# Two-layer hybrid network: Hyena convolution, mLSTM and latent attention with feed-forward

A Trainium2 kernel in Tile, and a series of changes to it. Each change is traced through the code, then its result is given.

The kernel keeps 768 tokens, 512 latent and 256 context, as eight feature slices of 128 partitions and carries them through a Hyena and mLSTM layer, an attention layer, feed-forward blocks and a final norm. Most large matmuls take operands that `split` has divided into a rounded high part and a remainder, and `mm3` and `gemm` add three products of these parts in PSUM. Weights stream through the sync queue into the two-buffered tags `raw`, `wh` and `wl`, while larger activations live in numbered single-buffer slots that successive tiles reuse. PSUM is fully shared out: two `g` tiles of two banks, three `m` tiles and one `a` tile make eight banks. Semaphores are generated from the recorded accesses to each tile, and a slot passes to its next tile when the last access to the present one is done.

## The inputs

The reference program's inputs, by name, type and shape:

~~~text
x: float32 [1, 512, 1024]
c: float32 [1, 1024]
ctx: float32 [1, 256, 1024]
c_ctx: float32 [1024]
ada_w_0: float32 [1024, 6144]
ada_b_0: float32 [6144]
norm_mix_0: float32 [1024]
norm_ffn_0: float32 [1024]
w_in_0: float32 [1024, 3600]
hy_conv_w: float32 [3, 1536]
hy_conv_b: float32 [1536]
hy_fw1: float32 [33, 64]
hy_fb1: float32 [64]
hy_fw2: float32 [64, 64]
hy_fb2: float32 [64]
hy_fw3: float32 [64, 1024]
hy_freq: float32 [64]
hy_bias: float32 [512]
ml_conv_w: float32 [3, 1024]
ml_gate_b: float32 [16]
ml_norm_g: float32 [512]
w_out_0: float32 [1024, 1024]
ffn_up_0: float32 [1024, 5632]
ffn_conv_w_0: float32 [3, 2816]
ffn_conv_b_0: float32 [2816]
ffn_down_0: float32 [2816, 1024]
ada_w_1: float32 [1024, 6144]
ada_b_1: float32 [6144]
norm_mix_1: float32 [1024]
norm_ffn_1: float32 [1024]
mla_w_down: float32 [1024, 704]
mla_q_norm: float32 [384]
mla_kv_norm: float32 [256]
mla_w_uq: float32 [384, 1536]
mla_w_ukv: float32 [256, 2048]
mla_w_o: float32 [1024, 1024]
ffn_up_1: float32 [1024, 5632]
ffn_conv_w_1: float32 [3, 2816]
ffn_conv_b_1: float32 [2816]
ffn_down_1: float32 [2816, 1024]
final_norm: float32 [1024]
~~~

## The kernel

This version passes the check below. Parts that the changes do not touch are left out, as marked.

~~~python
import math
from contextlib import ExitStack
import concourse.bass as bass
import concourse.tile as tile
from concourse import mybir
from concourse._compat import with_exitstack
F32 = mybir.dt.float32
F32R = mybir.dt.float32r
I32 = mybir.dt.int32
AF = mybir.ActivationFunctionType
ALU = mybir.AluOpType
AX = mybir.AxisListType
PSUM = bass.MemoryType.PSUM
DRAM = bass.MemoryType.DRAM
P = 128
NL, NC, T = 512, 256, 768
D = 1024
KD = D // P
FF = 2816
NF = FF // P
EPS = 1e-6
Q_SCALE = 128 ** -0.5
MLA_SCALE = 192 ** -0.5
MAGIC = 12582912.0
NEG = -1.0e30
ALL = ((0, NL), (NL, NC))
LAT = ((0, NL),)
HALF = ((0, NC), (NC, NC))
CTX = ((NL, NC),)
THIRD = HALF + CTX
VEC = [
# ... lines 32 to 37 left out
VOFF, NV = {}, 0
# ... lines 39 to 41 left out
GROUPS = (8, 8, 6)
NCST = 3 * P + 20
@with_exitstack
def hybrid_kernel(ctx: ExitStack, tc: tile.TileContext, A, out, dbg=None):
    nc = tc.nc
    pe, act, dve, pool, sync = nc.tensor, nc.scalar, nc.vector, nc.gpsimd, nc.sync
    cp = ctx.enter_context(tc.tile_pool(name="cp", bufs=1))
    sp = ctx.enter_context(tc.tile_pool(name="sp", bufs=2))
    wp = ctx.enter_context(tc.tile_pool(name="wp", bufs=2))
    ap = ctx.enter_context(tc.tile_pool(name="ap", bufs=2))
    tp = ctx.enter_context(tc.tile_pool(name="tp", bufs=5))
    sl = ctx.enter_context(tc.tile_pool(name="sl", bufs=1))
    pg = ctx.enter_context(tc.tile_pool(name="pg", bufs=2, space=PSUM))
    pm = ctx.enter_context(tc.tile_pool(name="pm", bufs=3, space=PSUM))
    pa = ctx.enter_context(tc.tile_pool(name="pa", bufs=1, space=PSUM))
    dp = ctx.enter_context(tc.tile_pool(name="dp", bufs=1, space=DRAM))
    count = [0]
    def nm(s):
        count[0] += 1
        return f"{s}_{count[0]}"
    def temp(n=T, dt=F32):
        return tp.tile([P, n], dt, tag="t", name=nm("t"))
    def temp2(n=T, dt=F32):
        return tp.tile([P, n], dt, tag="u", name=nm("u"), bufs=4)
    def slot(i, shape, dt=F32):
        return sl.tile(shape, dt, tag=f"s{i}", name=nm("s"))
    def gtile():
        return pg.tile([P, 1024], F32, tag="g", name=nm("g"))
    def mtile():
        return pm.tile([P, 512], F32, tag="m", name=nm("m"))
    def atile():
        return pa.tile([P, 512], F32, tag="a", name=nm("a"))
    def f32(t):
        return t.bitcast(F32)
    def tt(o, a, b, op):
        return dve.tensor_tensor(o, a, b, op=op)
    def stt(o, a, s, b, op0, op1):
        return dve.scalar_tensor_tensor(o, a, s, b, op0=op0, op1=op1)
    def split(h, l, src, eng=dve):
        act.copy(h, src)
        eng.tensor_tensor(l, src, f32(h), op=ALU.subtract)
    def mm3(o, s, m, start, stop):
        pe.matmul(o, s[0], m[0], start=start, stop=False)
        pe.matmul(o, s[0], m[1], start=False, stop=False)
        pe.matmul(o, s[1], m[0], start=False, stop=stop)
    def load_w(src, n, raw=None, eng=dve, hold=None):
        if raw is None:
            raw = wp.tile([P, 1024], F32, tag="raw", name=nm("raw"))
            sync.dma_start(raw[:, :n], src)
        if hold:
            h, l = (slot(i, [P, 1024], F32R) for i in hold)
        else:
            h = wp.tile([P, 1024], F32R, tag="wh", name=nm("wh"))
            l = wp.tile([P, 1024], F32R, tag="wl", name=nm("wl"))
        split(h[:, :n], l[:, :n], raw[:, :n], eng)
        return h, l
    def load_wk(src, nk, eng=dve, hold=None):
        h, l = load_w(src.rearrange("p k m -> p (k m)"), nk * P, eng=eng, hold=hold)
        return tuple(t[:, : nk * P].rearrange("p (k m) -> p k m", m=P) for t in (h, l))
    def gemm(ps, w, mv, rng, k0=0, ks=None, first=True, last=True):
        ks = range(len(mv)) if ks is None else ks
        for k in ks:
            for i, (a, b) in enumerate(((0, 0), (0, 1), (1, 0))):
                for r, (lo, n) in enumerate(rng):
                    pe.matmul(
                        ps[r][:, :n] if type(ps) is list else ps[:, lo:lo + n], w[a][:, k - k0, :], mv[k][b][:, lo:lo + n],
                        start=first and k == ks[0] and i == 0,
                        stop=last and k == ks[-1] and i == 2,
                    )
# ... lines 111 to 117 left out
    vecs = cp.tile([P, NV], F32, name="vecs")
    sync.dma_start(vecs, A["vecs"])
    cT = cp.tile([P, KD, 2], F32, name="cT")
    sync.dma_start(cT, A["cT"])
    def vec(name):
        o, c = VOFF[name]
        return vecs[:, o:o + c]
    hs_z = [ap.tile([P, 512], F32, tag="acc", name=nm("acc"))[:, :n] for _, n in ALL]
# ... lines 126 to 134 left out
    cst = cp.tile([P, NCST], F32, name="cst")
# ... lines 136 to 138 left out
    identR = cp.tile([P, P], F32R, name="identR")
    dve.tensor_copy(identR, ident)
    ones = cp.tile([P, 2], F32, name="ones")
    dve.memset(ones, 1.0)
    x = []
    def load_x(slots):
        for i in range(len(slots)):
            s = slot(slots[i], [P, 2, T])
            k = len(x)
            sync.dma_start(s, A["xT"][:, k:k + 2, :])
            x.extend([s[:, 0, :], s[:, 1, :]])
# ... lines 150 to 163 left out
    def norm_acc(acc, xa, first, eng=dve):
        if first:
            act.activation(acc, xa, AF.Square)
        else:
            sq = temp()[:, :xa.shape[1]]
            act.activation(sq, xa, AF.Square)
            eng.tensor_tensor(acc, acc, sq, op=ALU.add)
    def norm_scale(acc, n, dim, mid=None):
        nt = n // P
        ps = mtile()
        for i in range(nt):
            pe.matmul(ps[:, i:i + 1], acc[:, i * P:(i + 1) * P], ones[:, 0:1], start=True, stop=True)
        ms = sp.tile([P, 6], F32, tag="n1", name=nm("ms"))[:, :nt]
        y = sp.tile([P, 6], F32, tag="n2", name=nm("y"))[:, :nt]
        t = sp.tile([P, 6], F32, tag="n3", name=nm("nt"))[:, :nt]
        dve.tensor_scalar(ms, ps[:, :nt], 1.0 / dim, EPS, op0=ALU.mult, op1=ALU.add)
        rsqrt(y, ms, t)
        if mid:
            mid()
        g = [mtile() for _ in range((nt + 3) // 4)]
        for i in range(nt):
            o = g[i // 4][:, i % 4 * P:(i % 4 + 1) * P]
            pe.matmul(o, y[:, i:i + 1].to_broadcast([P, P]), ident, start=True, stop=True)
        return g
    def norm_apply(xa, g, a, b, dst, rng, eng=dve):
        n = sum(r[1] for r in rng)
        t = temp()
# ... lines 191 to 194 left out
        for i, (lo, m) in enumerate(rng):
            s = slice(lo, lo + m)
            if b is None:
                act.activation(h[:, s], t[:, s], AF.Copy, scale=a[i])
                stt(l[:, s], t[:, s], a[i], f32(h[:, s]), ALU.mult, ALU.subtract)
            else:
                act.activation(h[:, s], t[:, s], AF.Identity, scale=a[i], bias=b[i])
                pool.tensor_scalar(f[:, s], t[:, s], a[i], b[i], op0=ALU.mult, op1=ALU.add)
        if b is not None:
            eng.tensor_tensor(l[:, :n], f[:, :n], f32(h[:, :n]), op=ALU.subtract)
    if dbg:
        dbg(nc, 'modulation')
    sc = cp.tile([P, KD, 2], F32, name="sc")
    act.activation(sc, cT, AF.Silu)
    mods = [cp.tile([P, 48, 2], F32, name=f"mod{i}") for i in range(2)]
    def ada_store(layer, chunk, ps, nc_):
        bias = vec(f"ada_b_{layer}")[:, 4 * chunk:4 * chunk + 4].unsqueeze(2).to_broadcast([P, 4, nc_])
        o = mods[layer][:, 4 * chunk:4 * chunk + 4, 0:nc_]
        tt(o, ps[:, :4 * nc_].rearrange("p (m c) -> p m c", c=nc_), bias, ALU.add)
    def ada_raw():
        return ap.tile([P, 1024], F32, tag="ada", name=nm("ada"))
    scs = cp.tile([P, KD, 4], F32R, name="scs")
    split(scs[:, :, 0:2], scs[:, :, 2:4], sc)
    comb = cst[0:4, 3 * P:3 * P + 2]
    def ada_pe(layer, ch, fast):
        y = mtile()
        nr = 4 if fast else 2
        for u in range(4):
            n = (4 * ch + u) % 10
            raw = slot(4 + n, [P, 1024]) if n < 8 else ada_raw()
            sync.dma_start(raw, A[f"ada_{layer}"][ch, u])
            w = load_w(None, 1024, raw) if fast else [raw]
            for kk in range(2):
                k = 2 * u + kk
                for i in range(len(w)):
                    pe.matmul(y[0:nr, :], (scs if fast else sc)[:, k, :], w[i][:, kk * 512:(kk + 1) * 512],
                              start=k == 0 and i == 0, stop=k == 7 and i == len(w) - 1)
        ys = temp()[:, :512]
        act.copy(ys[0:nr, :], y[0:nr, :])
        ps = atile()
        for m in range(4):
            pe.matmul(ps[:, 2 * m:2 * m + 2], ys[0:nr, m * P:(m + 1) * P], comb[0:nr, :], start=True, stop=True)
        ada_store(layer, ch, ps, 2)
    fill = []
    def step():
        while fill:
            try:
                next(fill[0])
                return
            except StopIteration:
                fill.pop(0)
    def ada_dve(layer, chunks, nc_):
        for ch in chunks:
            accs = [ap.tile([P, 512], F32, tag="acc", name=nm("acc")) for _ in range(nc_)]
            for u in range(4):
                raw = ada_raw()
                sync.dma_start(raw, A[f"ada_{layer}"][ch, u])
                for kk in range(2):
                    k = 2 * u + kk
                    r = raw[:, kk * 512:(kk + 1) * 512]
                    for c in range(nc_):
                        if k == 0:
# ... lines 257 to 266 left out
    def mod_ab(layer, which, gain, n=2):
        m = mods[layer][:, :, 0:n]
        a = cp.tile([P, KD, 2], F32, name=nm("A"))
# ... lines 270 to 273 left out
    def gate(layer, which, k, c):
        return mods[layer][:, (2 + 3 * which) * KD + k, c:c + 1]
    def cols(a, k):
        return [a[:, k, c:c + 1] for c in range(a.shape[2])]
    def norm_seg(xs, acc, a, b, dst, seg):
        lo, n = seg
        c = slice(int(lo >= NL), int(lo >= NL) + 1)
        s = slice(lo, lo + n)
        g = norm_scale(part(acc, lo, n), n, D)
        def apply():
            for k in range(KD):
                norm_apply(xs[k][:, s], g, [a[:, k, c]], [b[:, k, c]], [t[:, s] for t in dst[k]], ((0, n),), pool if k % 4 == 3 else dve)
# ... lines 286 to 294 left out
    kd = dp.tile([6, P, 1536], F32, name="kd")
# ... lines 296 to 310 left out
    def filter_mlp():
        sin_layer(hs_w3[:33, 1024:1088], 33, "hy_fb1")
        sin_layer(hs_w3[:64, 1088:1152], 64, "hy_fb2")
    ks, kv = [], []
    def filters(lo, hi):
        for i in range(lo, hi):
            g = gtile()
            for c in range(2):
                pe.matmul(g[:, c * 512:(c + 1) * 512], hs_z[i // 4][:64, i % 4 * P:(i % 4 + 1) * P], hs_w3[:64, c * 512:(c + 1) * 512],
                          start=True, stop=True)
            e = temp2()[:, :512]
            act.activation(e, hs_b[:, 0:512], AF.Exp, scale=vec("tneg")[:, i:i + 1])
            hf, hb = temp2()[:, :512], e
            stt(hf, e, 0.05, g[:, 0:512], ALU.add, ALU.mult)
            stt(hb, e, 0.05, g[:, 512:1024], ALU.add, ALU.mult)
            if i % 3 == 0:
                kv[:] = [slot(12 + 4 * (i // 3) + n, [P, 3, 512], F32R) for n in range(4)]
            s, s2 = [kv[n][:, i % 3, :] for n in (0, 1)], [kv[n][:, i % 3, :] for n in (2, 3)]
            ke, ko = temp2()[:, :512], temp2()[:, :512]
            if i in (0, 4):
                pool.memset(hb[0:1, :], 0.0)
            tt(ke, hf, hb, ALU.add)
            tt(ko, hf, hb, ALU.subtract)
            if i in (0, 4):
                tt(ke[0:1, :], ke[0:1, :], hs_b[0:1, 512:1024], ALU.add)
            for (h_, l_), v_ in ((s, ke), (s2, ko)):
                act.copy(h_, v_)
                pool.tensor_tensor(l_, v_, f32(h_), op=ALU.subtract)
            ks.append((s, s2))
    def filter_spectra():
        for seg in range(2):
            nt = 4 - 2 * seg
            kt = ks[4 * seg:4 * seg + nt]
            for j in range(nt):
                w = load_wk(A["dft_f%d" % seg][j], 2 * nt)
                g = gtile()
                for part in range(2):
                    for t in range(nt):
                        wi = part * nt + t
                        mm3(g[:, part * 512:(part + 1) * 512], (w[0][:, wi, :], w[1][:, wi, :]), kt[t][part],
                            t == 0, t == nt - 1)
                kr, ki = temp2()[:, :512], temp2()[:, :512]
                act.copy(kr, g[:, 0:512])
                act.copy(ki, g[:, 512:1024])
                o = kd[4 * seg + j].rearrange("p (a b) -> p a b", b=512)
                sync.dma_start(o[:, 0, :], kr)
                if j == 0:
                    ny = mtile()
                    for t in range(nt):
                        mm3(ny[0:2, :], (w[0][:, nt + t, 0:2], w[1][:, nt + t, 0:2]), kt[t][0], t == 0, t == nt - 1)
                    kb = temp2()[:, :512]
                    pool.tensor_scalar(kb, kr, 1.0, None, op0=ALU.mult)
                    act.copy(kb[0:1, :], ny[0:1, :])
                    pool.memset(ki[0:1, :], 0.0)
                    kr = kb
                sync.dma_start(o[:, 1, :], ki)
                sync.dma_start(o[:, 2, :], kr)
    filter_mlp()
    ada_pe(0, 0, False)
    acc = temp()
    for i in range(2):
        load_x([2 * i, 2 * i + 1])
        for k in range(4 * i, 4 * i + 4):
            norm_acc(acc, x[k], k == 0)
    ada_pe(0, 1, True)
    ada_pe(0, 2, False)
    g_first = norm_scale(acc, T, D, lambda: ada_pe(0, 3, False))
    filters(0, 4)
    if dbg:
        dbg(nc, 'layer 0: norm, input projection')
    w_first = [load_wk(A["w_in"][j], KD) for j in (8, 4)]
    a, b = mod_ab(0, 0, "norm_mix_0")
    h = new_h(range(4, 12))
    for k in range(KD):
        norm_apply(x[k], g_first, cols(a, k), cols(b, k), h[k], ALL)
    def conv(ps, w, bias, dst, rng):
        for r, (lo, n) in enumerate(rng):
            d, s = dst[:, lo:lo + n], ps[r][:, :n] if type(ps) is list else ps[:, lo:lo + n]
            if bias is None:
                act.activation(d, s, AF.Copy, scale=w[:, 1:2])
            else:
                act.activation(d, s, AF.Identity, scale=w[:, 1:2], bias=bias)
            stt(d[:, 1:], s[:, :n - 1], w[:, 0:1], d[:, 1:], ALU.mult, ALU.add)
            stt(d[:, :n - 1], s[:, 1:], w[:, 2:3], d[:, :n - 1], ALU.mult, ALU.add)
    hcw = vec("hy_conv_w").rearrange("p (j w) -> p j w", w=3)
    hcb = vec("hy_conv_b")
    mcw = vec("ml_conv_w").rearrange("p (j w) -> p j w", w=3)
    x0d = dp.tile([4, P, T], F32, name="x0d")
    yhd = dp.tile([4, P, T], F32, name="yhd")
    sgd = dp.tile([4, P, T], F32, name="sgd")
    win = A["w_in"]
    gs = [slot(i, [P, 2, T]) for i in range(2)]
    fill.append(ada_dve(0, range(4, 10), 2))
    for j in range(4):
        wv, wx = w_first if j == 0 else [load_wk(win[n + j], KD) for n in (8, 4)]
        gv = gtile()
        gx = gtile() if j else [atile(), mtile()]
        if j == 0:
            gemm_pair(gv, wv, gx, wx, h, ALL)
        else:
            gemm(gv, wv, h, ALL)
            gemm(gx, wx, h, ALL)
        vt, xt = (ada_raw() for _ in range(2)) if j == 0 else (temp(), temp())
        vt, xt = vt[:, :T], xt[:, :T]
        conv(gv, hcw[:, 8 + j, :], hcb[:, 8 + j:9 + j], vt, ALL)
        conv(gx, hcw[:, 4 + j, :], hcb[:, 4 + j:5 + j], xt, ALL)
        pool.tensor_tensor(vt, vt, xt, op=ALU.mult)
        for lo, n in ALL:
            m, d = n // 2, gs[j // 2][:, j % 2, :]
            a_, b_ = vt[:, lo:lo + m], vt[:, lo + m:lo + n][:, ::-1]
            pool.tensor_tensor(d[:, lo:lo + m], a_, b_, op=ALU.add)
            pool.tensor_tensor(d[:, lo + m:lo + n], a_, b_, op=ALU.subtract)
        if j == 0:
            filters(4, 6)
            filter_spectra()
        for _ in range(2):
            step()
    scr = slot(20, [P, T + 6 * P + 16])
    pick = scr[:48, T + 6 * P:]
    tt(pick, ident[:48, 0:16], ident[:48, 32:48], ALU.add)
    wg = slot(21, [P, KD, 48], F32R)
    raw = ada_raw()[:, :KD * 16]
    sync.dma_start(raw, A["w_g"])
    pool.memset(f32(wg), 0.0)
    split(wg[:, :, 0:16], wg[:, :, 32:48], raw.rearrange("p (k m) -> p k m", m=16))
    gT = []
    for i in range(6):
        ps = mtile()
        for j in range(4):
            pe.transpose(ps[:, j * P:(j + 1) * P], gs[j // 2][:, j % 2, i * P:(i + 1) * P], ident)
        if i % 3 == 0:
            gh, gl = (slot(n + 10 * (i // 3), [P, 3, 512], F32R) for n in (2, 3))
        o = (gh[:, i % 3, :], gl[:, i % 3, :])
        split(o[0], o[1], ps)
        gT.append(o)
    for j in range(4):
        w = load_wk(win[j], KD)
        g = gtile()
        gemm(g, w, h, ALL)
        t = temp()
        conv(g, hcw[:, j, :], hcb[:, j:j + 1], t, ALL)
        sync.dma_start(x0d[j], t)
        for _ in range(1):
            step()
    if dbg:
        dbg(nc, 'hyena long convolution')
    def load_d(src, n, dst):
        raw = wp.tile([P, 1024], F32, tag="raw", name=nm("raw"))
        sync.dma_start(raw[:, :n], src)
        w = dst[:, 0, :n], dst[:, 1, :n]
        split(*w, raw[:, :n])
        return w
    def load_iv(src):
        return load_d(src, 512, ap.tile([P, 2, 512], F32R, tag="ada", name=nm("ada")))
    def spectrum(seg, j):
        nt = 2 - seg
        n = 4 * seg + j
        odd = int(j >= nt)
        gt = gT[4 * seg:4 * seg + 2 * nt]
        kk = slot(14 + n % 2, [P, 3, 512])
        sync.dma_start(kk.rearrange("p a b -> p (a b)"), kd[n])
        w = load_d(A["dft_x%d" % seg][j].rearrange("p k m -> p (k m)"), 2 * nt * P, slot(21 * (n % 2), [P, 2, 512], F32R))
        w = [t.rearrange("p (k m) -> p k m", m=P) for t in w]
        if seg:
            pr, pi = mtile(), mtile()
        else:
            g = gtile()
            pr, pi = g[:, 0:512], g[:, 512:1024]
        for part, ps in ((0, pr), (1, pi)):
            for t in range(nt):
                wi = part * nt + t
                mm3(ps, (w[0][:, wi, :], w[1][:, wi, :]), gt[(part ^ odd) * nt + t], t == 0, t == nt - 1)
        u1, u2, u3, u4 = (temp2()[:, :512] for _ in range(4))
        yr, yi = slot(16 + n % 2, [P, 2, 512], F32R), slot(18 + n % 2, [P, 2, 512], F32R)
        tt(u1, pr, kk[:, 0, :], ALU.mult)
        tt(u3, pr, kk[:, 1, :], ALU.mult)
        tt(u2, pi, kk[:, 1, :], ALU.mult)
        tt(u4, pi, kk[:, 2, :], ALU.mult)
        pool.tensor_tensor(u1, u1, u2, op=ALU.subtract)
        split(yr[:, 0, :], yr[:, 1, :], u1, pool)
        pool.tensor_tensor(u3, u3, u4, op=ALU.add)
        split(yi[:, 0, :], yi[:, 1, :], u3, pool)
        return yr, yi
    def out_gate(hd):
        w = load_wk(win[20 + hd], KD)
        g = gtile()
        gemm(g, w, h, ALL)
        t = temp()
        act.activation(t, g[:, :T], AF.Sigmoid)
        act.activation(t, t, AF.Copy, scale=vec("ml_norm_g")[:, hd:hd + 1])
        sync.dma_start(sgd[hd], t)
    def inverse(j, c, ys, y, iv, w, first, last, half=None):
        for part in range(2):
            d = ys
            if half is not None:
                d = ys[:, (part ^ half) * w:(part ^ half) * w + w]
            mv = tuple(v[:, part * w:(part + 1) * w] for v in iv)
            o = slice(c * P, (c + 1) * P)
            mm3(d, (y[part][:, 0, o], y[part][:, 1, o]), mv, first and part == 0, last and part == 1)
    gw = cp.tile([P, 8, 64], F32, name="gw")
    bb = cp.tile([P, 2, 64], F32, name="bb")
    ga, cm, mprev, rl = (cp.tile([P, 64], F32, name=nm("gv")) for _ in range(4))
    grR = cp.tile([P, 16], F32R, name="grR")
    maskR = cp.tile([P, 2, P], F32R, name="maskR")
    ex = cp.tile([P, 4, 64], F32, name="ex")
    wst, wss, dec, emt = (ex[:, i, :] for i in range(4))
    rrs = slot(1, [P, 2, 512], F32R)
    def gates():
        gg = gtile()
        for k in range(KD):
            for i in range(2):
                for lo, n in ALL:
                    pe.matmul(gg[:48, lo:lo + n], wg[:, k, :], h[k][i][:, lo:lo + n],
                              start=k == 0 and i == 0, stop=k == KD - 1 and i == 1)
        gsb = scr[:, 0:T]
        act.copy(gsb[:48, :], gg[:48, :T])
        yield
        ps = gtile()
        gps = ps[:, :96].rearrange("p (i c) -> p i c", c=16)
        for i in range(6):
            pe.matmul(gps[:, i, :], gsb[:48, i * P:(i + 1) * P], pick, start=True, stop=True)
        ig, fg, e1, e2, s2, lf, amax, rr = (gw[:, i, :] for i in range(8))
        gb = vec("ml_gate_b")
        for o, off in ((ig, 0), (fg, 4)):
            dve.memset(o, 20.0 if off else 0.0)
            v = o.rearrange("p (d s) -> p d s", d=2)[:, :, :24].rearrange("p d (j c) -> p d j c", c=4)
            def bc(b, n):
                return gb[:, b:b + 4].unsqueeze(1).to_broadcast([P, n, 4])
            tt(v[:, 0, 0:2, :], gps[:, 4:6, off:off + 4], bc(off, 2), ALU.add)
            tt(v[:, 0, 2:6, :], gps[:, 0:4, off:off + 4], bc(off, 4), ALU.add)
            tt(v[:, 1, :, :], gps[:, ::-1, 8 + off:12 + off], bc(8 + off, 6), ALU.add)
        dve.tensor_scalar(e1, fg, -1.0, None, op0=ALU.mult)
        tt(e1, e1, fg, ALU.min)
# ... lines 544 to 549 left out
        for c in (13, 11, 9, 7, 5, 3):
            stt(e2, e2, 1.0 / c, s2, ALU.add, ALU.mult)
        stt(e2, e2, 1.0, e1, ALU.add, ALU.mult)
        dve.tensor_scalar(fg, fg, 0.0, None, op0=ALU.min)
        stt(lf, e2, -2.0, fg, ALU.mult, ALU.add)
        yield
        ps = gtile()
        for d in range(2):
            pe.matmul(ps[:, d * 32:d * 32 + 32], tri[d], lf[:, d * 32:d * 32 + 32], start=True, stop=True)
# ... lines 559 to 579 left out
        def stp(t, j):
            return t.rearrange("p (d s) -> p d s", d=2)[:, :, 4 * j:4 * j + 4]
# ... lines 582 to 586 left out
        yield
        ps = gtile()
        pe.transpose(ps[:64, :P], rr, ident)
        hm = scr[:64, T + 2 * P:T + 6 * P]
        sync.dma_start(hm, A["headmask"])
        hm3 = hm.rearrange("p (h t) -> p h t", t=P)
        stt(hm3, hm3, -1.0, ps[:64, :P].unsqueeze(1).to_broadcast([64, 4, P]), ALU.mult, ALU.mult)
        split(rrs[:64, 0, :], rrs[:64, 1, :], hm)
        dve.tensor_copy(grR[:64, :], grp)
        mk = scr[:, 0:2 * P]
        sync.dma_start(mk, A["cst"][:, NCST:])
        dve.tensor_copy(maskR, mk.rearrange("p (d t) -> p d t", d=2))
        tt(ex[:, 0, :], mprev, rr, ALU.subtract)
        tt(ex[:, 1, :], ga, rl, ALU.subtract)
        tt(ex[:, 2, :], mprev, rl, ALU.subtract)
        stt(ex[:, 3, :], bb[:, 0, :], -1.0, rr, ALU.mult, ALU.subtract)
        act.activation(ex, ex, AF.Exp)
        yield
    gate_ = gates()
    yc = [spectrum(1, 0)]
    next(gate_)
    yc.append(spectrum(1, 1))
    out_gate(0)
    next(gate_)
    yl = [spectrum(0, 0)]
    g0 = gtile()
    iv = [load_iv(A["dft_i1"][j]) for j in range(2)]
    for c in range(4):
        ys = g0[:, c * NC:(c + 1) * NC]
        for j in range(2):
            inverse(j, c, ys, yc[j], iv[j], NC, j == 0, j == 1)
        xt = temp()[:, :NC]
        sync.dma_start(xt, x0d[c][:, NL:])
        tt(xt, xt, ys, ALU.mult)
        sync.dma_start(yhd[c][:, NL:], xt)
    ysl = [mtile(), mtile(), mtile(), atile()]
    for j in range(4):
        if j < 3:
            yl.append(spectrum(0, j + 1))
            if j < 2:
                out_gate(j + 1)
        next(gate_)
        iv = load_iv(A["dft_i0"][j])
        for c in range(4):
            inverse(j, c, ysl[c], yl[j], iv, NC, j == 0, j == 3, j // 2)
    next(gate_)
    for c in range(4):
        t, xt = temp2()[:, :NL], temp()[:, :NL]
        sync.dma_start(xt, x0d[c][:, :NL])
        act.copy(t, ysl[c])
        y = temp2()[:, :NL]
        pool.tensor_tensor(y[:, :NC], t[:, :NC], t[:, NC:], op=ALU.add)
        pool.tensor_tensor(y[:, NC:][:, ::-1], t[:, :NC], t[:, NC:], op=ALU.subtract)
        pool.tensor_tensor(y, y, xt, op=ALU.mult)
        sync.dma_start(yhd[c][:, :NL], y)
    if dbg:
        dbg(nc, 'mLSTM inputs')
    g0, g1, m0, m1 = gtile(), gtile(), mtile(), mtile()
    vps = [g0[:, 0:512], g0[:, 512:], g1[:, 0:512], g1[:, 512:], m0, m1]
    for u in range(4):
        w = load_w(A["w_v"][u], 1024)
        order = [(kk, i) for kk in range(2) for i in range(6)] if u < 3 else [(kk, i) for i in range(6) for kk in range(2)]
        for kk, i in order:
            k = 2 * u + kk
            mm3(vps[i], tuple(hh[:, i * P:(i + 1) * P] for hh in h[k]),
                tuple(t[:, kk * 512:(kk + 1) * 512] for t in w), k == 0, k == KD - 1)
        for _ in range(2 if u < 2 else 1):
            step()
    V1 = []
    for s in range(2):
        v = slot(20 + s, [P, 3, 4, P + 1])
        pool.memset(v[:, :, :, P:], 1.0)
        for i in range(3):
            src = vps[3 * s + i].rearrange("p (h d) -> p h d", d=P)
            if i % 2:
                dve.tensor_copy(v[:, i, :, :P], src)
            else:
                act.copy(v[:, i, :, :P], src)
            V1.append(v[:, i, :, :])
    S = [slot(i, [P, 3, 4, P]) for i in (14, 15)]
    kt = [slot(i, [P, 3, 4, P]) for i in (16, 17)]
    qsl = [slot(i, [P, 2, T]) for i in (2, 3)]
    qs = [qsl[hd // 2][:, hd % 2, :] for hd in range(4)]
    for hd in range(4):
        wq = load_wk(win[12 + hd], KD)
        g = gtile()
        gemm(g, wq, h, ALL)
        t = temp()
        conv(g, mcw[:, hd, :], None, t, ALL)
        act.activation(t, t, AF.Silu)
        act.activation(qs[hd], t, AF.Copy, scale=Q_SCALE)
        for _ in range(2):
            step()
        wk = load_wk(win[16 + hd], KD)
        g = gtile()
        gemm(g, wk, h, ALL)
        t = temp()
        conv(g, mcw[:, 4 + hd, :], None, t, ALL)
        act.activation(t, t, AF.Silu)
        if hd == 3:
            out_gate(3)
        for s in range(2):
            m0, m1 = mtile(), mtile()
            for i in range(3):
                c = slice((3 * s + i) * P, (3 * s + i + 1) * P)
                o = slice(i * P, (i + 1) * P)
                pe.matmul(m0[:, o], t[:, c], qs[hd][:, c], start=True, stop=True)
                pe.transpose(m1[:, o], t[:, c], ident)
            act.copy(S[s][:, :, hd, :], m0[:, :3 * P].rearrange("p (i t) -> p i t", t=P))
            dve.tensor_copy(kt[s][:, :, hd, :], m1[:, :3 * P].rearrange("p (i t) -> p i t", t=P))
        step()
    if dbg:
        dbg(nc, 'mLSTM recurrence')
    order = ((4, 5, 0, 1, 2, 3), (5, 4, 3, 2, 1, 0))
    hsl = [slot(i, [P, 3, 4, P]) for i in (18, 19)]
    hsum = [hsl[i // 3][:, i % 3, :, :] for i in range(6)]
# ... lines 703 to 706 left out
    def finish(i):
        hi = hsum[i]
        ss = sp.tile([P, 4], F32, tag="o1", name=nm("ss"))
        y = sp.tile([P, 4], F32, tag="o2", name=nm("oy"))
        t = sp.tile([P, 4], F32, tag="o3", name=nm("ot"))
        tr = temp()[:, :512].rearrange("p (h d) -> p h d", d=P)
        for hd in range(4):
            act.activation(tr[:, hd, :], hi[:, hd, :], AF.Square, accum_out=ss[:, hd:hd + 1])
        dve.tensor_scalar(ss, ss, 1.0 / P, EPS, op0=ALU.mult, op1=ALU.add)
        rsqrt(y, ss, t)
        tt(tr, hi, y.unsqueeze(2).to_broadcast([P, 4, P]), ALU.mult)
        def rest():
            ps = mtile()
            for hd in range(4):
                pe.transpose(ps[:, hd * P:(hd + 1) * P], tr[:, hd, :], ident)
            sg = temp()[:, :512].rearrange("p (h d) -> p h d", d=P)
            sync.dma_start(sg, sgd.rearrange("h p t -> p h t")[:, :, i * P:(i + 1) * P])
            tt(hi, sg, ps.rearrange("p (h d) -> p h d", d=P), ALU.mult)
            if i < 4:
                c = slice(i * P, (i + 1) * P)
                split(mixl[0][:, :, c], mixl[1][:, :, c], hi[:, 0:3, :], pool)
                split(mixl[2][:, 0, c], mixl[2][:, 1, c], hi[:, 3, :])
        return rest
    def col(n):
        j, d = divmod(n, 2)
        return j, d, order[d][j], d * 32 + 4 * j
    def weights(n):
        j, d, i, co = col(n)
        ps = mtile()
        pe.matmul(ps, identR, maskR[:, d:d + 1, :].to_broadcast([P, 4, P]), start=True, stop=False)
        for r in range(2):
            pe.matmul(ps, grR[:64, co // 4:co // 4 + 1].to_broadcast([64, P]), rrs[:64, r, :], start=False, stop=r == 1)
        W = Wn[:, n % 2]
        for hd in range(4):
            act.activation(W[:, hd, :], ps[:, hd * P:(hd + 1) * P], AF.Exp, bias=ga[:, co + hd:co + hd + 1])
        tt(W, W, S[i // 3][:, i % 3, :, :], ALU.mult)
        if j == 5:
            return W, None
        kw = kwn[:, n % 2]
        pool.tensor_tensor(kw, kt[i // 3][:, i % 3, :, :], wss[:, co:co + 4].unsqueeze(2).to_broadcast([P, 4, P]),
                           op=ALU.mult)
        return W, kw
    def quad():
        return gtile().rearrange("p (a b) -> p a b", b=512)[:, :, :258].rearrange("p a (c v) -> p a c v", v=129)
    def output(n, pr):
        j, d, i, co = col(n)
        num = temp()[:, :516].rearrange("p (h v) -> p h v", v=129)
        nq = num.rearrange("p (a c) v -> p a c v", c=2)
        if j:
            b = quad()
            for hd in range(4):
                pe.matmul(b[:, hd // 2, hd % 2, :], qs[hd][:, i * P:(i + 1) * P], Cs[d][:, hd, :], start=True, stop=True)
            for hd in range(4):
                act.activation(num[:, hd, :], b[:, hd // 2, hd % 2, :], AF.Copy, scale=wst[:, co + hd:co + hd + 1])
        a = quad()
        for hd in range(4):
            pe.matmul(a[:, hd // 2, hd % 2, :], pr[:, hd, :], V1[i][:, hd, :], start=True, stop=True)
        if j:
            tt(nq, nq, a, ALU.add)
        else:
            act.copy(nq, a)
        den = sp.tile([P, 4], F32, tag="den", name=nm("den"))
        nd = num[:, :, 128]
        stt(den, nd, -1.0, nd, ALU.mult, ALU.max)
        tt(den, den, emt[:, co:co + 4], ALU.max)
        dve.reciprocal(den, den)
        if not done[i]:
            tt(hsum[i], num[:, :, 0:P], den.unsqueeze(2).to_broadcast([P, 4, P]), ALU.mult)
        else:
            for hd in range(4):
                stt(hsum[i][:, hd, :], num[:, hd, 0:P], den[:, hd:hd + 1], hsum[i][:, hd, :], ALU.mult, ALU.add)
        done[i] += 1
    def update(n, kr):
        j, d, i, co = col(n)
        for p in range(2):
            u = mtile()[:, :258].rearrange("p (h v) -> p h v", v=129)
            for q in range(2):
                hd = 2 * p + q
                pe.matmul(u[:, q, :], kr[:, hd, :], V1[i][:, hd, :], start=True, stop=True)
            if j == 0:
                act.copy(Cs[d][:, 2 * p:2 * p + 2, :], u)
            else:
                for q in range(2):
                    hd = 2 * p + q
                    stt(Cs[d][:, hd, :], Cs[d][:, hd, :], dec[:, co + hd:co + hd + 1], u[:, q, :], ALU.mult, ALU.add)
    def project(w, mv, layer, which, m, rng, acc=None, off=0):
# ... lines 793 to 795 left out
        for lo, n in full:
            s = slice(lo, lo + n)
            stt(x[m][:, s], g[:, s], gate(layer, which, m, int(lo >= NL)), x[m][:, s], ALU.mult, ALU.add)
            if acc is not None:
                norm_acc(part(acc, lo, n), x[m][:, s], m == 0)
    def passes(src, nk, mv, layer, which, segs, acc, norm):
        for m in range(KD - 2):
            project(load_wk(src(m), nk), mv, layer, which, m, segs, acc)
        w = [load_wk(src(m), nk) for m in (KD - 2, KD - 1)]
        apply = None
        for seg in segs:
            for i in range(2):
                project(w[i], mv, layer, which, KD - 2 + i, (seg,), acc)
            nxt = norm(seg)
            if apply:
                apply()
            apply = nxt
        return apply
    hys = [slot(i, [P, 3, NL], F32R) for i in (7, 8, 9)]
    hyl = []
    for c in range(4):
        t = temp2()[:, :NL]
        sync.dma_start(t, yhd[c][:, :NL])
        hyl.append(tuple(hys[n // 3][:, n % 3, :] for n in (2 * c, 2 * c + 1)))
        split(hyl[c][0], hyl[c][1], t, pool)
    wk_ = [weights(0)]
    mixl = None
    due, late = [], []
    for n in range(10):
        wk_.append(weights(n + 1))
        output(n, wk_[n][0])
        update(n, wk_[n][1])
        if len(late) > 1 or late and n > 6:
            late.pop(0)()
        if due and n in (3, 5):
            late.append(finish(due.pop(0)))
        if done[col(n)[2]] == 2:
            due.append(col(n)[2])
    while fill:
        step()
    wk_.append(weights(11))
    if dbg:
        dbg(nc, 'output projection')
# ... lines 839 to 841 left out
    for c in range(4):
        if c % 2 == 0:
            s = ap.tile([P, 2, 2, NC], F32R, tag="ada", name=nm("ada"))
        t = temp()[:, :NC]
        sync.dma_start(t, yhd[c][:, NL:])
        hyc.append((s[:, c % 2, 0, :], s[:, c % 2, 1, :]))
        split(hyc[c][0], hyc[c][1], t)
    mixc = [slot(i, [P, 4, NC], F32R) for i in (4, 11)]
    split(*(t.rearrange("p h (i d) -> p i h d", d=P) for t in mixc), hsl[1][:, 1:3, :, :])
    mvc = hyc + [(mixc[0][:, i, :], mixc[1][:, i, :]) for i in range(4)]
    acc = [ap.tile([P, 512], F32, tag="acc", name=nm("acc")) for _ in ALL]
    a, b = mod_ab(0, 1, "norm_ffn_0")
    hslots = (0, 1, 20, 21, 2, 3, 4, 11)
    def out_ctx(ms):
        for m in ms:
            project(load_wk(A["w_out"][m], KD, dve), mvc, 0, 0, m, CTX, acc, NL)
# ... lines 858 to 920 left out
    def tail_0(src, ng, acts):
        a, b = mod_ab(1, 0, "norm_mix_1")
        bh, bl = (cp.tile([P, KD, 2], F32R, name=nm("b")) for _ in range(2))
# ... lines 924 to 938 left out
    xd = dp.tile([KD, P, NL], F32, name="xd")
# ... lines 940 to 952 left out
    def down(j, lat):
# ... lines 954 to 957 left out
        wb = sp.tile([P, 2], F32, tag="wb", name=nm("wb"))
# ... lines 959 to 962 left out
        return g, wb, ((0, 0, NL), (NL, NL + 2, NC))
    def finish_down(dst, g, wb, pieces):
        for lo, po, n in pieces:
            d = dst[:, lo:lo + n]
# ... lines 967 to 974 left out
    def queries():
        for i in range(3):
            finish_down(qar[i], *down(i, True))
            norm_acc(accq, qar[i], i == 0)
# ... lines 979 to 998 left out
    def values(qr_):
        VH, VL = (slot((7, 9)[qr_ % 2] + n, [P, 6, 256], F32R) for n in range(2))
# ... lines 1001 to 1040 left out
    def scores(hd, qt, rs, kn, qq):
# ... lines 1042 to 1050 left out
        mx = sp.tile([P, 1], F32, tag="mx", name=nm("mx"))
        sm = sp.tile([P, 1], F32, tag="sm", name=nm("sm"))
# ... lines 1053 to 1067 left out
    def mixed(po, hd, pr_, V, pp):
        vs = slice(hd % 2 * P, (hd % 2 + 1) * P)
        for i in range(6):
            mm3(po[:, pr_ * 256:(pr_ + 1) * 256], (V[0][:, i, vs], V[1][:, i, vs]), (pp[0][:, i, :], pp[1][:, i, :]),
                i == 0, i == 5)
# ... lines 1073 to 1077 left out
    for hd in range(4, 8):
        if hd < 6:
            o = ap.tile([P, 2, NL], F32R, tag="ada", name=nm("ada"))
# ... lines 1081 to 1084 left out
    V = [values(0)]
# ... lines 1086 to 1088 left out
    for n in range(34):
        if n < 32:
            hd, qt = divmod(n, 4)
            pts[n] = scores(hd, qt, rs[hd // 2], *kq[hd])
            if qt == 1 and hd < 7:
                kq.append((head_k(hd + 1), head_q(hd + 1)))
            if qt == 3 and hd % 2 and hd < 7:
                rs.append(rope_q(hd // 2 + 1))
            if qt == 0 and hd % 2 and hd < 7:
                V.append(values((hd + 1) // 2))
        if 1 <= n < 33:
            i = (n - 1) // 2
            if n % 2:
                pps[i] = [slot(b_ + i % 2, [P, 6, 256], F32R) for b_ in (0, 20)]
            flip(pts.pop(n - 1), pps[i], (n - 1) % 2)
        if n >= 3 and n % 2:
            i = (n - 3) // 2
            hd, pr_ = divmod(i, 2)
            if pr_ == 0:
                pos[hd] = atile()
            mixed(pos[hd], hd, pr_, V[hd // 2], pps.pop(i))
            if pr_ == 1:
                split(oh[hd][0], oh[hd][1], pos.pop(hd))
    xs = []
    for i in range(3):
        n = min(3, KD - 3 * i)
        s = slot((12, 13, 14)[i], [P, 3, NL])
        sync.dma_start(s[:, :n, :], xd[3 * i:3 * i + n].rearrange("k p t -> p k t"))
        xs.append(s)
        for k in range(n):
            x[3 * i + k] = s[:, k, :]
    acc = temp()[:, :NL]
    a, b = mod_ab(1, 1, "norm_ffn_1", 1)
    h = new_h((0, 1, 20, 21, 4, 6, 11, 15))
    apply = passes(lambda m: A["w_o"][m], KD, oh, 1, 0, HALF, acc, lambda seg: norm_seg(x, acc, a, b, h, seg))
    acc2 = temp()[:, :NL]
    fn = vec("final_norm")
    def final(seg):
        lo, n = seg
        s = slice(lo, lo + n)
        pk = (2, 5) if lo else range(6)
        for k in pk:
            act.activation(x[k][:, s], x[k][:, s], AF.Copy, scale=fn[:, k:k + 1])
        g = norm_scale(acc2[:, s], n, D)[0][:, :n]
        def apply():
            gc = temp()[:, :n]
            act.copy(gc, g)
            for i, ks in ((0, (0, 1, 2)), (1, (3, 4, 5)), (2, (6, 7))):
                for k in ks:
                    if k in pk:
                        pool.tensor_tensor(x[k][:, s], x[k][:, s], gc, op=ALU.mult)
                    else:
                        stt(x[k][:, s], x[k][:, s], fn[:, k:k + 1], g, ALU.mult, ALU.mult)
                o = out[ks[0] * P:(ks[-1] + 1) * P, s].rearrange("(k p) t -> p k t", p=P)
                sync.dma_start(o, xs[i][:, :len(ks), s])
        return apply
    def tail_1(src, ng, acts):
        return passes(src, ng, acts, 1, 1, HALF, acc2, final)
    apply = ffn(1, h, LAT, HALF, apply, tail_1, (7, 8, 9, 10, 18, 19, 16, 17, 5, 2), (18, 19))
    apply()
def constants():
# ... lines 1150 to 1152 left out
    i = np.arange(P)
    ident = np.eye(P)
    trif = (i[:, None] <= i[None, :]).astype(f)
    trib = (i[:, None] >= i[None, :]).astype(f)
# ... lines 1157 to 1159 left out
    c["cst"] = np.concatenate(
        [ident, trif, trib, small, np.where(trif > 0, 0, NEG), np.where(trib > 0, 0, NEG)], 1).astype(f)
    c["headmask"] = np.repeat(np.tile(np.eye(4), (16, 1)), P, axis=1).astype(f)
    zs, tn = [], []
# ... lines 1164 to 1173 left out
    c["absd"] = np.tile(np.abs(deltas)[None], (P, 1)).astype(f)
    for seg, L in enumerate((NL, NC)):
# ... lines 1176 to 1180 left out
        C, S = np.cos(ang), np.sin(ang)
# ... lines 1182 to 1185 left out
        def tiles(ms, nr):
            return np.stack([
                np.stack([M[r * P:(r + 1) * P, j * P:(j + 1) * P] for M in ms for r in range(nr)], 1)
                for j in range(L // P)]).astype(f)
# ... lines 1190 to 1204 left out
    c["rope"] = np.stack([np.tile(cos, (2, 1)), np.tile(sin, (2, 1))], 1).astype(f)
    return c
def layout(inp):
# ... lines 1208 to 1210 left out
    def units(w):
        K, M = w.shape
        return np.ascontiguousarray(w.reshape(K // P, P, M // P, P).transpose(2, 1, 0, 3))
    def rows(a):
        return np.ascontiguousarray(a.reshape(-1, P, a.shape[-1]).transpose(1, 0, 2))
    vecs = np.zeros((P, NV), np.float32)
    for name, (o, n) in VOFF.items():
        if name == "tneg":
            v = c["tneg"]
        elif name == "ml_gate_b":
            v = np.tile(inp[name][None], (P, 1))
# ... lines 1222 to 1257 left out
def build(shapes, dbg=None):
    import concourse.bacc as bacc
    nc = bacc.Bacc("TRN2", target_bir_lowering=False, num_devices=1)
    A = {n: nc.dram_tensor(f"in_{n}_dram", s, F32, kind="ExternalInput").ap() for n, s in shapes.items()}
    out = nc.dram_tensor("out_0_dram", (D, NL), F32, kind="ExternalOutput").ap()
# ... lines 1263 to 1273 left out
~~~

## The check

Each version is built for the chip and then run in the instruction-level simulator with its race detector on. The run must end, and the outputs must be finite and agree with the reference within bounds. A version can fail by a data race (a PSUM bank conflict among them), a semaphore race, a deadlock, NaN or inf, wrong values, a read of memory that it has not written, or a refusal by the build. The simulator fills memory that was never written with NaN and refuses most reads of bytes that still belong to an earlier tile. Tile gives a tile its slot at its first write; tiles of one tag take their slots in the order in which the code first writes them, while other ready work may be reordered; a deadlock over slots is found when the kernel is built.

## Change 1, to the kernel above

~~~diff
--- before.py
+++ after.py
@@ -425,14 +425,6 @@
             filter_spectra()
         for _ in range(2):
             step()
-    scr = slot(20, [P, T + 6 * P + 16])
-    pick = scr[:48, T + 6 * P:]
-    tt(pick, ident[:48, 0:16], ident[:48, 32:48], ALU.add)
-    wg = slot(21, [P, KD, 48], F32R)
-    raw = ada_raw()[:, :KD * 16]
-    sync.dma_start(raw, A["w_g"])
-    pool.memset(f32(wg), 0.0)
-    split(wg[:, :, 0:16], wg[:, :, 32:48], raw.rearrange("p (k m) -> p k m", m=16))
     gT = []
     for i in range(6):
         ps = mtile()
@@ -515,8 +507,16 @@
     ex = cp.tile([P, 4, 64], F32, name="ex")
     wst, wss, dec, emt = (ex[:, i, :] for i in range(4))
     rrs = slot(1, [P, 2, 512], F32R)
+    scr = slot(20, [P, T + 6 * P + 16])
+    pick = scr[:48, T + 6 * P:]
+    tt(pick, ident[:48, 0:16], ident[:48, 32:48], ALU.add)
     def gates():
         gg = gtile()
+        raw = wp.tile([P, 1024], F32, tag="raw", name=nm("raw"))[:, :KD * 16]
+        sync.dma_start(raw, A["w_g"])
+        wg = slot(0, [P, KD, 48], F32R)
+        pool.memset(f32(wg), 0.0)
+        split(wg[:, :, 0:16], wg[:, :, 32:48], raw.rearrange("p (k m) -> p k m", m=16))
         for k in range(KD):
             for i in range(2):
                 for lo, n in ALL:
@@ -1114,7 +1114,6 @@
         n = min(3, KD - 3 * i)
         s = slot((12, 13, 14)[i], [P, 3, NL])
         sync.dma_start(s[:, :n, :], xd[3 * i:3 * i + n].rearrange("k p t -> p k t"))
-        xs.append(s)
         for k in range(n):
             x[3 * i + k] = s[:, k, :]
     acc = temp()[:, :NL]
@@ -1125,22 +1124,12 @@
     fn = vec("final_norm")
     def final(seg):
         lo, n = seg
-        s = slice(lo, lo + n)
-        pk = (2, 5) if lo else range(6)
-        for k in pk:
-            act.activation(x[k][:, s], x[k][:, s], AF.Copy, scale=fn[:, k:k + 1])
-        g = norm_scale(acc2[:, s], n, D)[0][:, :n]
+        g = norm_scale(acc2[:, lo:lo + n], n, D)[0]
         def apply():
-            gc = temp()[:, :n]
-            act.copy(gc, g)
-            for i, ks in ((0, (0, 1, 2)), (1, (3, 4, 5)), (2, (6, 7))):
-                for k in ks:
-                    if k in pk:
-                        pool.tensor_tensor(x[k][:, s], x[k][:, s], gc, op=ALU.mult)
-                    else:
-                        stt(x[k][:, s], x[k][:, s], fn[:, k:k + 1], g, ALU.mult, ALU.mult)
-                o = out[ks[0] * P:(ks[-1] + 1) * P, s].rearrange("(k p) t -> p k t", p=P)
-                sync.dma_start(o, xs[i][:, :len(ks), s])
+            for k in range(KD):
+                t = temp()[:, :n]
+                stt(t, x[k][:, lo:lo + n], fn[:, k:k + 1], g[:, :n], ALU.mult, ALU.mult)
+                sync.dma_start(out[k * P:(k + 1) * P, lo:lo + n], t)
         return apply
     def tail_1(src, ng, acts):
         return passes(src, ng, acts, 1, 1, HALF, acc2, final)
~~~

The change moves the gate-weight preparation (scr, pick, wg) to after rrs and into gates(), with wg in slot 0 and raw from wp, and lets final write its scaled rows through temp() tiles with one DMA per k. Two things are to be checked: whether wg's turn in slot 0 fits between the tiles of gs and spectrum, and whether final's temp() tiles find buffers while acc2 is live.

Slot 0 has one buffer. After the `x` tile that `load_x` puts there, the code first writes there, in turn, `gs[0]`, the `w` of `spectrum(1, 0)` (n = 4, so `21 * (n % 2)` is 0), `wg`, and the `w` of `spectrum(0, 0)`. `gs[0]` is last read by the transposes of the `gT` loop, and the first `w` by `mm3` inside `spectrum(1, 0)`. `wg` is last read by the 32 matmuls into `gg`, ahead of the first `yield`, and that `next(gate_)` stands before `spectrum(0, 0)`. No tile needs a later holder of the slot in order to finish, so `wg` fits. Its `raw` is one of two buffers and is free after `split`.

Tag `t` has 5 buffers, and `acc2` holds one. In `passes` the second segment's `norm(seg)` precedes the first `apply()`, so every `norm_scale` read of `acc2` stands ahead of `final`'s tiles. Each of the 16 tiles, 2 segments by 8 `k`, is written by one `stt` and read by one DMA, so buffers return as stores complete. The 16 stores of 128 by 256 cover `out` once.

Verdict: it passes the check.

Result: the version passed the check.

## Change 2, to the kernel above

~~~diff
--- before.py
+++ after.py
@@ -425,14 +425,6 @@
             filter_spectra()
         for _ in range(2):
             step()
-    scr = slot(20, [P, T + 6 * P + 16])
-    pick = scr[:48, T + 6 * P:]
-    tt(pick, ident[:48, 0:16], ident[:48, 32:48], ALU.add)
-    wg = slot(21, [P, KD, 48], F32R)
-    raw = ada_raw()[:, :KD * 16]
-    sync.dma_start(raw, A["w_g"])
-    pool.memset(f32(wg), 0.0)
-    split(wg[:, :, 0:16], wg[:, :, 32:48], raw.rearrange("p (k m) -> p k m", m=16))
     gT = []
     for i in range(6):
         ps = mtile()
@@ -515,8 +507,16 @@
     ex = cp.tile([P, 4, 64], F32, name="ex")
     wst, wss, dec, emt = (ex[:, i, :] for i in range(4))
     rrs = slot(1, [P, 2, 512], F32R)
+    scr = slot(20, [P, T + 6 * P + 16])
+    pick = scr[:48, T + 6 * P:]
+    tt(pick, ident[:48, 0:16], ident[:48, 32:48], ALU.add)
     def gates():
         gg = gtile()
+        raw = wp.tile([P, 1024], F32, tag="raw", name=nm("raw"))[:, :KD * 16]
+        sync.dma_start(raw, A["w_g"])
+        wg = slot(0, [P, KD, 48], F32R)
+        pool.memset(f32(wg), 0.0)
+        split(wg[:, :, 0:16], wg[:, :, 32:48], raw.rearrange("p (k m) -> p k m", m=16))
         for k in range(KD):
             for i in range(2):
                 for lo, n in ALL:
@@ -528,7 +528,9 @@
         ps = gtile()
         gps = ps[:, :96].rearrange("p (i c) -> p i c", c=16)
         for i in range(6):
-            pe.matmul(gps[:, i, :], gsb[:48, i * P:(i + 1) * P], pick, start=True, stop=True)
+            for q in (0, 32):
+                c = slice(q, q + 16)
+                pe.matmul(gps[:, i, :], gsb[c, i * P:(i + 1) * P], ident[c, c], start=q == 0, stop=q > 0)
         ig, fg, e1, e2, s2, lf, amax, rr = (gw[:, i, :] for i in range(8))
         gb = vec("ml_gate_b")
         for o, off in ((ig, 0), (fg, 4)):
~~~

The change moves the gate-weight preparation into gates() with wg in slot 0, and replaces the pick matmul by two accumulating matmuls on rows 0:16 and 32:48 of gsb. Two things are to be checked: whether each pair of matmuls leaves the sum of both row groups in gps with finished columns kept, and whether wg's place in slot 0 fits the order of spectrum's tiles there.

The first matmul of a pair reads `gsb[c, i * P:(i + 1) * P]` and `ident[c, c]` on partitions 0 to 15, the second on partitions 32 to 47. Both write the same 16 columns of `gps` on all 128 partitions, inside one bank of `ps`. The flags alone would do: `start=q == 0` clears bits and keeps finished columns' data, and the second matmul adds.

The operands, however, start at partitions 0 and 32, which are two row tiles of the array. The Trainium skill's page "PSUM — Partial Sum Buffer" states that different row tiles may not access one bank at the same time, that software must order them, and that from 4 fp32 columns on the chip raises error 1004. Here it is 16 columns in four quadrants. Between the two calls in `for q in (0, 32):` no other engine touches `ps`, so no wait separates them, already at i = 0.

In slot 0, `wg` is last read before the first `yield`, ahead of `spectrum(0, 0)`; that order holds. The pair of writes is a data race.

Verdict: it fails with a data race.

Result: the version failed with a data race.

~~~text
PsumBankConflict: PSUM bank conflict (core 0): PE WRITE(g_297_1837) and the earlier PE WRITE(g_297_1837) both use PSUM bank 0, partitions 0-31, and nothing orders them: the earlier instruction is PE instruction #931 and engine PE is only synchronized with PE instructions through #882. PSUM collision: two Tensor Engine matmuls from different row tiles (stationary operands at SBUF partitions 0 and 32, tiling mode 32x128) write the same PSUM bank quadrant (partitions 0-127 and 0-127) without ordering. The PE array runs different row tiles of one tiling mode concurrently; on trn2 this is NRT error 1004 (PSUM_COLLISION) at 4 or more fp32 columns per matmul and silently wrong sums at 1-2 columns. Order the two with a semaphore wait, or put them on different banks. (neuron-cc's scheduler fences such pairs, in a pass concourse does not run; Tile serializes the accesses to each PSUM bank.)
[cut]
~~~

## Change 3, on top of change 1

~~~diff
--- before.py
+++ after.py
@@ -220,8 +220,8 @@
         y = mtile()
         nr = 4 if fast else 2
         for u in range(4):
-            n = (4 * ch + u) % 10
-            raw = slot(4 + n, [P, 1024]) if n < 8 else ada_raw()
+            n = (4 * ch + u) % 6
+            raw = slot(8 + n, [P, 1024]) if n < 4 else ada_raw()
             sync.dma_start(raw, A[f"ada_{layer}"][ch, u])
             w = load_w(None, 1024, raw) if fast else [raw]
             for kk in range(2):
@@ -229,7 +229,7 @@
                 for i in range(len(w)):
                     pe.matmul(y[0:nr, :], (scs if fast else sc)[:, k, :], w[i][:, kk * 512:(kk + 1) * 512],
                               start=k == 0 and i == 0, stop=k == 7 and i == len(w) - 1)
-        ys = temp()[:, :512]
+        ys = slot(4 + ch, [P, 512])
         act.copy(ys[0:nr, :], y[0:nr, :])
         ps = atile()
         for m in range(4):
@@ -366,13 +366,12 @@
                 sync.dma_start(o[:, 1, :], ki)
                 sync.dma_start(o[:, 2, :], kr)
     filter_mlp()
-    ada_pe(0, 0, False)
     acc = temp()
     for i in range(2):
         load_x([2 * i, 2 * i + 1])
         for k in range(4 * i, 4 * i + 4):
             norm_acc(acc, x[k], k == 0)
-    ada_pe(0, 1, True)
+        ada_pe(0, i, i in (1,))
     ada_pe(0, 2, False)
     g_first = norm_scale(acc, T, D, lambda: ada_pe(0, 3, False))
     filters(0, 4)
@@ -446,14 +445,6 @@
             step()
     if dbg:
         dbg(nc, 'hyena long convolution')
-    def load_d(src, n, dst):
-        raw = wp.tile([P, 1024], F32, tag="raw", name=nm("raw"))
-        sync.dma_start(raw[:, :n], src)
-        w = dst[:, 0, :n], dst[:, 1, :n]
-        split(*w, raw[:, :n])
-        return w
-    def load_iv(src):
-        return load_d(src, 512, ap.tile([P, 2, 512], F32R, tag="ada", name=nm("ada")))
     def spectrum(seg, j):
         nt = 2 - seg
         n = 4 * seg + j
@@ -461,13 +452,9 @@
         gt = gT[4 * seg:4 * seg + 2 * nt]
         kk = slot(14 + n % 2, [P, 3, 512])
         sync.dma_start(kk.rearrange("p a b -> p (a b)"), kd[n])
-        w = load_d(A["dft_x%d" % seg][j].rearrange("p k m -> p (k m)"), 2 * nt * P, slot(21 * (n % 2), [P, 2, 512], F32R))
-        w = [t.rearrange("p (k m) -> p k m", m=P) for t in w]
-        if seg:
-            pr, pi = mtile(), mtile()
-        else:
-            g = gtile()
-            pr, pi = g[:, 0:512], g[:, 512:1024]
+        w = load_wk(A["dft_x%d" % seg][j], 2 * nt)
+        g = gtile()
+        pr, pi = g[:, 0:512], g[:, 512:1024]
         for part, ps in ((0, pr), (1, pi)):
             for t in range(nt):
                 wi = part * nt + t
@@ -507,28 +494,18 @@
     ex = cp.tile([P, 4, 64], F32, name="ex")
     wst, wss, dec, emt = (ex[:, i, :] for i in range(4))
     rrs = slot(1, [P, 2, 512], F32R)
-    scr = slot(20, [P, T + 6 * P + 16])
-    pick = scr[:48, T + 6 * P:]
-    tt(pick, ident[:48, 0:16], ident[:48, 32:48], ALU.add)
+    scr = slot(20, [P, T + 6 * P])
     def gates():
         gg = gtile()
-        raw = wp.tile([P, 1024], F32, tag="raw", name=nm("raw"))[:, :KD * 16]
-        sync.dma_start(raw, A["w_g"])
-        wg = slot(0, [P, KD, 48], F32R)
-        pool.memset(f32(wg), 0.0)
-        split(wg[:, :, 0:16], wg[:, :, 32:48], raw.rearrange("p (k m) -> p k m", m=16))
-        for k in range(KD):
-            for i in range(2):
-                for lo, n in ALL:
-                    pe.matmul(gg[:48, lo:lo + n], wg[:, k, :], h[k][i][:, lo:lo + n],
-                              start=k == 0 and i == 0, stop=k == KD - 1 and i == 1)
+        wg = load_w(A["w_g"], KD * 16)
+        gemm(gg[:16, :], [w[:, :KD * 16].rearrange("p (k m) -> p k m", m=16) for w in wg], h, ALL)
         gsb = scr[:, 0:T]
-        act.copy(gsb[:48, :], gg[:48, :T])
+        act.copy(gsb[:16, :], gg[:16, :T])
         yield
         ps = gtile()
         gps = ps[:, :96].rearrange("p (i c) -> p i c", c=16)
         for i in range(6):
-            pe.matmul(gps[:, i, :], gsb[:48, i * P:(i + 1) * P], pick, start=True, stop=True)
+            pe.transpose(gps[:, i, :], gsb[:16, i * P:(i + 1) * P], ident[:16, :16])
         ig, fg, e1, e2, s2, lf, amax, rr = (gw[:, i, :] for i in range(8))
         gb = vec("ml_gate_b")
         for o, off in ((ig, 0), (fg, 4)):
@@ -607,10 +584,10 @@
     next(gate_)
     yc.append(spectrum(1, 1))
     out_gate(0)
+    iv = [load_w(A["dft_i1"][j], 512) for j in range(2)]
     next(gate_)
     yl = [spectrum(0, 0)]
     g0 = gtile()
-    iv = [load_iv(A["dft_i1"][j]) for j in range(2)]
     for c in range(4):
         ys = g0[:, c * NC:(c + 1) * NC]
         for j in range(2):
@@ -623,10 +600,9 @@
     for j in range(4):
         if j < 3:
             yl.append(spectrum(0, j + 1))
-            if j < 2:
-                out_gate(j + 1)
+            out_gate(j + 1)
         next(gate_)
-        iv = load_iv(A["dft_i0"][j])
+        iv = load_w(A["dft_i0"][j], 512)
         for c in range(4):
             inverse(j, c, ysl[c], yl[j], iv, NC, j == 0, j == 3, j // 2)
     next(gate_)
@@ -645,12 +621,12 @@
     vps = [g0[:, 0:512], g0[:, 512:], g1[:, 0:512], g1[:, 512:], m0, m1]
     for u in range(4):
         w = load_w(A["w_v"][u], 1024)
-        order = [(kk, i) for kk in range(2) for i in range(6)] if u < 3 else [(kk, i) for i in range(6) for kk in range(2)]
-        for kk, i in order:
+        for kk in range(2):
             k = 2 * u + kk
-            mm3(vps[i], tuple(hh[:, i * P:(i + 1) * P] for hh in h[k]),
-                tuple(t[:, kk * 512:(kk + 1) * 512] for t in w), k == 0, k == KD - 1)
-        for _ in range(2 if u < 2 else 1):
+            for i in range(6):
+                mm3(vps[i], tuple(hh[:, i * P:(i + 1) * P] for hh in h[k]),
+                    tuple(t[:, kk * 512:(kk + 1) * 512] for t in w), k == 0, k == KD - 1)
+        for _ in range(2):
             step()
     V1 = []
     for s in range(2):
@@ -683,8 +659,6 @@
         t = temp()
         conv(g, mcw[:, 4 + hd, :], None, t, ALL)
         act.activation(t, t, AF.Silu)
-        if hd == 3:
-            out_gate(3)
         for s in range(2):
             m0, m1 = mtile(), mtile()
             for i in range(3):
@@ -825,9 +799,9 @@
         wk_.append(weights(n + 1))
         output(n, wk_[n][0])
         update(n, wk_[n][1])
-        if len(late) > 1 or late and n > 6:
+        if late:
             late.pop(0)()
-        if due and n in (3, 5):
+        if due and n < 8:
             late.append(finish(due.pop(0)))
         if done[col(n)[2]] == 2:
             due.append(col(n)[2])
@@ -1109,7 +1083,6 @@
             mixed(pos[hd], hd, pr_, V[hd // 2], pps.pop(i))
             if pr_ == 1:
                 split(oh[hd][0], oh[hd][1], pos.pop(hd))
-    xs = []
     for i in range(3):
         n = min(3, KD - 3 * i)
         s = slot((12, 13, 14)[i], [P, 3, NL])
~~~

The change reassigns ada_pe's raw and ys tiles to other slots, lets spectrum, gates and the inverse stage load through load_w, loads the first iv pair before spectrum(0, 0), and reschedules out_gate, step and finish. Two things are to be checked: whether the two wh and wl buffers can serve iv and spectrum(0, 0) together, and whether rest() runs before mixl is set only for chunks 4 and 5.

`wp` has `bufs=2`, so `wh` and `wl` have two buffers each. The line `iv = [load_w(A["dft_i1"][j], 512) for j in range(2)]` takes both, and both are read up to c = 3 by `inverse(j, c, ys, yc[j], iv[j], NC, j == 0, j == 1)`. Ahead of that loop stands `yl = [spectrum(0, 0)]`, whose `load_wk` writes a third `wh` in `act.copy(h, src)`: two held, none free.

Running `inverse` early would release them, but it writes `g0`. Tiles of tag `g` are first written in code order, and the `g` of `spectrum(0, 0)` comes before `g0`. That `g` is first written by `mm3`, which reads `w`. So `w` waits for `iv`, `iv` for `inverse` into `g0`, `g0` for `g`, and `g` for `w`. The circle is closed.

At the other place, chunk 5 falls due after n = 2 and chunk 4 after n = 3, and their `rest()` calls come at n = 4 and n = 5. The next chunk falls due at n = 8, past `n < 8`. That part holds, but the build deadlocks.

Verdict: it deadlocks.

Result: the version deadlocked.

~~~text
DeadlockException: Deadlock detected!
Tile acc_410_2548 (needed by I-2552, InstTensorScalarPtr from kernel.py::257) is waiting for a slot of tag 'acc' of pool 'ap' (bufs=2); all of that tag's slots are held by acc_240_1449, acc_241_1450.
Tile ada_417_2604 (needed by I-2605, InstDMACopy from kernel.py::251) is waiting for a slot of tag 'ada' of pool 'ap' (bufs=2); all of that tag's slots are held by ada_412_2550, ada_413_2556.
Tile s_345_2134 (needed by I-2135, InstDMACopy from kernel.py::454) is waiting for a slot of tag 's14' of pool 'sl' (bufs=1); all of that tag's slots are held by s_305_1896.
Tile s_432_2736 (needed by I-2737, InstMemset from kernel.py::634) is waiting for a slot of tag 's20' of pool 'sl' (bufs=1); all of that tag's slots are held by s_266_1674.
[cut]
~~~

## Change 4, to the kernel above

~~~diff
--- before.py
+++ after.py
@@ -515,20 +515,18 @@
     ex = cp.tile([P, 4, 64], F32, name="ex")
     wst, wss, dec, emt = (ex[:, i, :] for i in range(4))
     rrs = slot(1, [P, 2, 512], F32R)
+    scr = slot(20, [P, T + 6 * P])
     def gates():
         gg = gtile()
-        for k in range(KD):
-            for i in range(2):
-                for lo, n in ALL:
-                    pe.matmul(gg[:48, lo:lo + n], wg[:, k, :], h[k][i][:, lo:lo + n],
-                              start=k == 0 and i == 0, stop=k == KD - 1 and i == 1)
+        wg = load_w(A["w_g"], KD * 16)
+        gemm(gg[:16, :], [w[:, :KD * 16].rearrange("p (k m) -> p k m", m=16) for w in wg], h, ALL)
         gsb = scr[:, 0:T]
-        act.copy(gsb[:48, :], gg[:48, :T])
+        act.copy(gsb[:16, :], gg[:16, :T])
         yield
         ps = gtile()
         gps = ps[:, :96].rearrange("p (i c) -> p i c", c=16)
         for i in range(6):
-            pe.matmul(gps[:, i, :], gsb[:48, i * P:(i + 1) * P], pick, start=True, stop=True)
+            pe.transpose(gps[:, i, :], gsb[:16, i * P:(i + 1) * P], ident[:16, :16])
         ig, fg, e1, e2, s2, lf, amax, rr = (gw[:, i, :] for i in range(8))
         gb = vec("ml_gate_b")
         for o, off in ((ig, 0), (fg, 4)):
~~~

The change computes the gates with load_w, gemm and 16-row transposes, and defines a second scr in slot 20, while the earlier scr, pick and slot-21 wg stay in the code. Two things are to be checked: whether the earlier slot-20 and slot-21 tiles release their slots to the later ones, and whether gemm and the transposes fill all that gates() reads from gsb and gps.

The earlier `scr` in slot 20 is touched by one instruction, `tt(pick, ident[:48, 0:16], ident[:48, 32:48], ALU.add)`. `gates()` no longer reads `pick`, so the tile is released after that write, and the new `scr` takes the slot at `act.copy(gsb[:16, :], gg[:16, :T])`. The earlier `wg` in slot 21 is touched by `pool.memset` and the two instructions of `split`. It is then free for the `w` of `spectrum(1, 1)`, n = 5. Inside `gates()`, `wg` is a local name bound to the `load_w` pair.

`gemm` issues 8 × 3 × 2 = 48 matmuls into `gg[:16, :]`. The ranges 0:512 and 512:768 lie in different banks, so each `start` clears the bits of its own sum only. The copy fills `gsb[:16, :]` over all 768 columns, and six transposes, all from partition 0, each write 16 columns, together the 96 of `gps`. By the Trainium skill's page "PSUM — Partial Sum Buffer" a start clears bits and not data, so earlier columns stay. The additions read columns up to `12 + off`, which is 16 at `off` = 4. All of them are written.

Verdict: it passes the check.

Result: the version passed the check.

## Change 5, on top of change 1

~~~diff
--- before.py
+++ after.py
@@ -507,9 +507,7 @@
     ex = cp.tile([P, 4, 64], F32, name="ex")
     wst, wss, dec, emt = (ex[:, i, :] for i in range(4))
     rrs = slot(1, [P, 2, 512], F32R)
-    scr = slot(20, [P, T + 6 * P + 16])
-    pick = scr[:48, T + 6 * P:]
-    tt(pick, ident[:48, 0:16], ident[:48, 32:48], ALU.add)
+    scr = slot(20, [P, T + 6 * P])
     def gates():
         gg = gtile()
         raw = wp.tile([P, 1024], F32, tag="raw", name=nm("raw"))[:, :KD * 16]
@@ -528,7 +526,9 @@
         ps = gtile()
         gps = ps[:, :96].rearrange("p (i c) -> p i c", c=16)
         for i in range(6):
-            pe.matmul(gps[:, i, :], gsb[:48, i * P:(i + 1) * P], pick, start=True, stop=True)
+            for q in (0, 32):
+                c = slice(q, q + 16)
+                pe.matmul(gps[:, i, :], gsb[c, i * P:(i + 1) * P], ident[c, c], start=q == 0, stop=q > 0)
         ig, fg, e1, e2, s2, lf, amax, rr = (gw[:, i, :] for i in range(8))
         gb = vec("ml_gate_b")
         for o, off in ((ig, 0), (fg, 4)):
@@ -1114,6 +1114,7 @@
         n = min(3, KD - 3 * i)
         s = slot((12, 13, 14)[i], [P, 3, NL])
         sync.dma_start(s[:, :n, :], xd[3 * i:3 * i + n].rearrange("k p t -> p k t"))
+        xs.append(s)
         for k in range(n):
             x[3 * i + k] = s[:, k, :]
     acc = temp()[:, :NL]
~~~

The change drops pick, shortens scr, sums rows 0:16 and 32:48 of gsb by two accumulating matmuls against blocks of ident, and restores xs.append(s). Two things are to be checked: whether each pair of matmuls leaves the sum of both row groups in gps with finished columns kept, and whether everything gates() keeps in scr lies within T + 6 * P columns.

With `c = slice(q, q + 16)` the loop issues two matmuls per `i`: stationary rows 0:16 of `gsb` with `start=True`, then rows 32:48 with `stop=True`. The stationary slice is 128 columns wide, so each writes 16 fp32 columns on all 128 partitions, and the six column groups share one bank of `ps`. As arithmetic the second would add to the first.

The row tile follows the start partition, here 0 and then 32. The Trainium skill's page "TensorE: Matmul & The Clock Gate" describes matmuls in distinct row groups as running concurrently, starting about 4 ns apart. Both write the same bank and the same four quadrants, two row tiles at 16 columns, which the chip reports as a PSUM collision. The two calls are adjacent on PE, and `ps` has no reader until `tt(v[:, 0, 0:2, :], ...)`, so no semaphore wait falls between them. The pair at i = 0 meets this first.

`scr` now has 1536 columns. `gsb` takes 0:768, `hm` 1024:1536 and `mk` 0:256, and `pick`, which began at 1536, is gone. Those slices fit, but the unordered pair is a data race.

Verdict: it fails with a data race.

Result: the version failed with a data race.

~~~text
PsumBankConflict: PSUM bank conflict (core 0): PE WRITE(g_297_1836) and the earlier PE WRITE(g_297_1836) both use PSUM bank 0, partitions 0-31, and nothing orders them: the earlier instruction is PE instruction #931 and engine PE is only synchronized with PE instructions through #882. PSUM collision: two Tensor Engine matmuls from different row tiles (stationary operands at SBUF partitions 0 and 32, tiling mode 32x128) write the same PSUM bank quadrant (partitions 0-127 and 0-127) without ordering. The PE array runs different row tiles of one tiling mode concurrently; on trn2 this is NRT error 1004 (PSUM_COLLISION) at 4 or more fp32 columns per matmul and silently wrong sums at 1-2 columns. Order the two with a semaphore wait, or put them on different banks. (neuron-cc's scheduler fences such pairs, in a pass concourse does not run; Tile serializes the accesses to each PSUM bank.)
[cut]
~~~
